# A change to a kernel

A Trainium2 kernel in Tile. Each change is traced through the code before it is run; then its result is given, and at the end why.

## The inputs

From the reference program:

~~~python
D_MODEL = 1024
BATCH = 1
SEQ = 1024
DEPTH = 2
DEC_BATCH = 8
DEC_SEQ = 1
PAST_LEN = 8192
PAGE_SIZE = 128
N_MIXERS = 2
N_RET_LAYERS = (DEPTH + 1) // 2
N_MLP_LAYERS = DEPTH // 2
RET_HEADS = 4
RET_DK = D_MODEL // RET_HEADS
RET_DV = 2 * RET_DK
RET_QKW = RET_HEADS * RET_DK
RET_VW = RET_HEADS * RET_DV
RET_CHUNK = 128
ROPE_BASE = 10000.0
MLP_WIDTH = 2 * D_MODEL
MLP_GROUPS = 8
MLP_GW = MLP_WIDTH // MLP_GROUPS
MLP_CHUNK = 128
ALPHA = (2 * DEPTH) ** 0.25
BETA = (8 * DEPTH) ** -0.25
LN_EPS = 1e-5
kernel_name = 'retnet_gmlp_interleaved_step'
_first_inputs = setup_inputs
_narrow_inputs = setup_inputs
~~~

The reference program's inputs, by name, type and shape:

~~~text
x_prompt: float32 [1, 1024, 1024]
x_sample: float32 [8, 1, 1024]
state_ret: float32 [1, 8, 4, 256, 512]
ln_gain: float32 [2, 1024]
ln_bias: float32 [2, 1024]
w_in_ret: float32 [1, 1024, 6144]
gn_gain_ret: float32 [1, 2048]
w_out_ret: float32 [1, 2048, 1024]
w_in_mlp: float32 [1, 1024, 6144]
ln_gain_mlp: float32 [1, 2048]
ln_bias_mlp: float32 [1, 2048]
w_spatial: float32 [1, 8, 128, 128]
b_spatial: float32 [1, 8, 128]
w_out_mlp: float32 [1, 2048, 1024]
~~~

## The kernel

This version passes the check below. Parts that the changes do not touch are left out, as marked.

~~~python
import math
from contextlib import ExitStack
import numpy as np
import concourse.bass as bass
import concourse.tile as tile
from concourse import mybir
from concourse._compat import with_exitstack
from concourse.masks import make_identity
F32 = mybir.dt.float32
F32R = mybir.dt.float32r
AF = mybir.ActivationFunctionType
ALU = mybir.AluOpType
PSUM = bass.MemoryType.PSUM
DRAM = bass.MemoryType.DRAM
D = 1024
SEQ = 1024
NB = 8
T = SEQ + NB
H = 4
DV = 512
KT = 8
TB = SEQ // 128
CH = 256
NCH = SEQ // CH
GR = 8
MW = 2048
PAST = 8192
# ... lines 28 to 34 stand in the diff
    nc = tc.nc
# ... lines 36 to 42 stand in the diff
    dram = ctx.enter_context(tc.tile_pool(name="dram", bufs=1, space=DRAM))
    def S(name, shape=(128, T), dt=F32):
        return big.tile(list(shape), dt, tag="s", name=name)
    def PS(name):
# ... lines 47 to 58 stand in the diff
    for _ in range(8):
        pe.transpose(warm[:, :128], ident, ident)
    mhalf = const.tile([128, 8], F32, name="mhalf")
    pool.memset(mhalf, -0.5)
    gneg = const.tile([128, 2 * H], F32, name="gneg")
    epsg = const.tile([128, 2 * H], F32, name="epsg")
    gng = const.tile([128, 16], F32, name="gng")
    bsp = const.tile([128, GR], F32, name="bsp")
    w00 = const.tile([NB, GR], F32, name="w00")
    b00 = const.tile([NB, GR], F32, name="b00")
    xd = const.tile([128, KT, 16], F32R, name="xd")
# ... lines 70 to 77 left out
    mdT = const.tile([128, 16, NB], F32, name="mdT")
    vst = const.tile([128, TB, GR, 6], F32, name="vst")
    vmv = const.tile([128, TB, 2], F32, name="vmv")
    vrs = const.tile([128, TB], F32, name="vrs")
# ... lines 82 to 87 left out
    gv_s = [dram.tile([128, TB, 256], F32, name=f"gv_s{g}") for g in range(GR)]
    y_s = [dram.tile([128, 4, SEQ], F32, name=f"y_s{q}") for q in range(4)]
    raw, W = {}, {}
    NP = a["w"].shape[0]
    def wload(p):
        if p >= NP:
            return
        for half in range(2):
            wload_half(p, half)
# ... lines 97 to 100 left out
    def wsplit(p, part, eng=dve):
        if p >= NP:
            return
        half, lo = divmod(part, 2)
        src = raw[p][half]
        if lo == 0:
            t = S(f"wh{p}_{half}", (128, 1024), F32R)
            act.copy(t, src)
            W.setdefault(p, []).append([t])
        else:
            t = S(f"wl{p}_{half}", (128, 1024), F32R)
# ... lines 112 to 118 stand in the diff
        for fn in todo:
            fn()
    def stream_step(p, g):
        run_later()
        if p in PAIRS:
            if g in (0, 2):
                wload(p + 2 + g // 2)
# ... lines 126 to 143 left out
        if 1 <= g <= 4 and p + 1 not in HOLD_SPLIT:
            wsplit(p + 1, g - 1)
    def wk(p, kt, n_kt_half, cols):
        half, k = divmod(kt, n_kt_half)
        hh, ll = W[p][half]
        return hh[:, k * cols:(k + 1) * cols], ll[:, k * cols:(k + 1) * cols]
    def fm_piece(p, xh, xl, evac, kt_outer=False, per_group=None):
        def one(ps, kt, blk, c):
# ... lines 152 to 158 stand in the diff
                per_group(kt)
                for c in range(3):
                    for b in range(2):
                        one(pss[c, b], kt, b, c)
            for c in range(3):
                evac(c, pss[c, 0], pss[c, 1])
            return
        for c in range(3):
# ... lines 167 to 175 left out
            evac(c, pss[0], pss[1])
    def tm_piece(p, xh, xl, xdec, evac, evac_dec, hook=None):
        n = 512 if p in PAIRS else 256
        def wt(kt):
            return wk(p + kt // 4, kt % 4, 2, 512) if p in PAIRS else wk(p, kt, 4, 256)
        for i in range(TB):
            stream_step(p, i)
            ps = PS(f"tm{p}_{i}")
# ... lines 184 to 190 stand in the diff
        ps = PS(f"tmd{p}")
        for kt in range(KT):
            wh, wl = wt(kt)
            mm(ps[:16, :n], xdec[:, kt, :], wh, kt == 0, False)
            mm(ps[:16, :n], xdec[:, kt, :], wl, False, kt == KT - 1)
        evac_dec(ps)
    def dec_fold(ps, n, name, then):
        t16 = small.tile([16, 512], F32, tag="t16", bufs=1, name=f"t16{name}")
# ... lines 199 to 202 left out
        def add():
            dve.tensor_tensor(r8[:, :n], t16[:8, :n], t8[:, :n], ALU.add)
            then(r8)
        later.append(add)
    def rstd_of(var, eps, np_, n, name):
        t = small.tile([128, 8], F32, tag="rs_t", name=f"rst{name}")
        r = small.tile([128, 8], F32, tag="rs_r", name=f"rsr{name}")
        if isinstance(eps, float):
            dve.tensor_scalar(t[:np_, :n], var, eps, None, ALU.add)
        else:
# ... lines 213 to 220 stand in the diff
    w0 = S("wr0_0", (128, 1024))
    w0h, w0l = S("wh0_0", (128, 1024), F32R), S("wl0_0", (128, 1024), F32R)
    raw[0], W[0] = [w0], [[w0h, w0l]]
    def xload(kt, k=1):
        xr[kt] = S(f"xr{kt}")
        for cs in cuts(T, k):
            sp.dma_start(xr[kt][:, cs], a["xT"][kt][:, cs])
    def w0load(kt):
        cs = slice(kt * 256, (kt + 1) * 256)
        sp.dma_start(w0[:, cs], a["w"][0, 0][:, cs])
    def w0split(kt):
        cs = slice(kt * 256, (kt + 1) * 256)
# ... lines 233 to 242 left out
    for kt in range(3, KT):
        xload(kt)
    cos, sin = S("cos"), S("sin")
    def xsplit(kt):
        if kt < 4:
# ... lines 248 to 255 stand in the diff
        if kt == 3:
            wload(1)
            sp.dma_start(cos, a["cos"])
            sp.dma_start(sin, a["sin"])
            sp.dma_start(gneg, a["gneg"])
            sp.dma_start(epsg, a["epsg"])
            sp.dma_start(gng, a["gng"])
            sp.dma_start(bsp, a["bsp"])
# ... lines 264 to 269 left out
    def rotary(p, h, is_k):
        st = {}
        def evac(c, p1, p2):
# ... lines 273 to 276 left out
            sl = slice(c * CW, (c + 1) * CW)
# ... lines 278 to 285 left out
            def dec():
                for b, t in enumerate((o1, o2)):
                    sp.dma_start(qk_s[h][:, 2 * is_k + b, :], t[:, :SEQ])
                    td = t[:, SEQ:T]
                    if is_k:
                        pool.tensor_scalar(kd_dec[:, h, b, :], td, 1.0 / 16.0, None, ALU.mult)
                    else:
                        pool.tensor_copy(qd_dec[:, h, b, :], td)
# ... lines 294 to 296 left out
        st = {}
        def evac(i, ps):
            if i % 2 == 0:
                st["t"] = S(f"v{p}_{i}", (128, 2, DV))
            t = st["t"]
            act.activation(t[:, i % 2, :], ps, AF.Copy, scale=gneg[:, 2 * h + i % 2:2 * h + i % 2 + 1])
            if i % 2 == 1:
                sp.dma_start(v_s[h][:, i - 1:i + 1, :], t)
        def dec(ps):
            dec_fold(ps, DV, f"v{p}", lambda r: sp.dma_start(vd_s[h], r))
        return evac, dec
    def g_evac(p, h, part):
        st = {}
        def evac(c, p1, p2):
            if c == 0:
                st["t"] = (S(f"g{p}_0"), S(f"g{p}_1"))
            sl = slice(c * CW, (c + 1) * CW)
            for b, ps in enumerate((p1, p2)):
                t = st["t"][b]
                act.activation(t[:, sl], ps[:, :CW], AF.Silu)
                if c == 2:
                    sp.dma_start(g_s[h][:, 2 * part + b, :], t[:, :SEQ])
                    act.copy(gd[:, 4 * h + 2 * part + b, :], t[:, SEQ:T])
# ... lines 320 to 354 left out
        hl = U[n]["hl"] = S(f"dhl{n}", (128, 2, DV), F32R)
# ... lines 356 to 361 left out
        hl = U.pop(n)["hl"]
# ... lines 363 to 375 left out
    def dec_norm(h):
        st = small.tile([128, 2, 6], F32, tag="st", bufs=4, name=f"dst{h}")
        mv = small.tile([128, 2, 2], F32, tag="mv", bufs=3, name=f"dmv{h}")
        ps = dec_ps.pop(h)[:NB, :]
        dve.bn_stats(st[:NB, 0, :], ps)
        dve.bn_aggr(mv[:NB, 0, :], st[:NB, 0, :])
        rs = rstd_of(mv[:NB, 0, 1:2], EPS, NB, 1, f"d{h}")
# ... lines 383 to 387 left out
    def dec_y(h, r):
        ps = PS(f"dyt{h}")
        for e in range(4):
            pe.transpose(ps[:, e * NB:(e + 1) * NB], r[:, e * 128:(e + 1) * 128], ident[:NB, :NB])
        for e in range(4):
            eb = 4 * h + e
            dve.tensor_scalar(ydT[:, eb, :], ps[:, e * NB:(e + 1) * NB], gng[:, eb:eb + 1], None, ALU.mult)
    def dec_gate():
# ... lines 396 to 402 stand in the diff
        if n >= NS:
            return
        h, c = divmod(n, NCH)
        r = R[n]
        r["qk"] = S(f"qk{n}", (128, 4, CH))
        r["v"] = S(f"vv{n}", (128, 2, DV))
        r["g"] = S(f"gg{n}", (128, 4, CH))
# ... lines 410 to 412 left out
    def r_split(n):
# ... lines 414 to 416 left out
        for k in ("qk", "v"):
            hh = S(f"{k}h{n}", (128, 1024), F32R)
            ll = S(f"{k}l{n}", (128, 1024), F32R)
            src = r[k].rearrange("p a b -> p (a b)")
# ... lines 421 to 428 left out
        ps = PS(f"kt{n}")
# ... lines 430 to 441 left out
        hh, ll = r["qkh"], r["qkl"]
# ... lines 443 to 498 left out
        sh, sl = r["s"]
# ... lines 500 to 503 left out
    def r_stat(n):
# ... lines 505 to 508 left out
        st = small.tile([128, 2, 6], F32, tag="st", bufs=4, name=f"st{n}")
# ... lines 510 to 515 left out
    def r_on(n):
# ... lines 517 to 519 left out
        rs = r["rs"]
# ... lines 521 to 523 left out
        for ib in range(2):
            act.activation(on[:, ib, :], r["o"][ib], AF.Identity, bias=nb[:, ib:ib + 1], scale=rs[:, ib:ib + 1])
        r["on"] = on
    def r_y(n):
        if n < 0:
            return
# ... lines 530 to 535 stand in the diff
                for ib in range(2):
                    pe.transpose(ps[:, e * CH + ib * 128:e * CH + (ib + 1) * 128],
# ... lines 538 to 544 stand in the diff
        def __init__(self, p0, ysrc, yload, ydec, xres, xdres, layer):
            self.p0, self.ysrc, self.yload, self.ydec = p0, ysrc, yload, ydec
            self.xres, self.xdres, self.layer = xres, xdres, layer
            self.st = {}
            self.pre, self.yhl, self.dps, self.L = {}, {}, [], {}
        def ysplit(self, q, t2):
            if q > 3:
                return
            src = self.ysrc(q, t2)
            hh = S(f"yh{self.p0}_{q}_{t2}", (128, 4, 256), F32R)
            ll = S(f"yl{self.p0}_{q}_{t2}", (128, 4, 256), F32R)
            act.copy(hh, src)
            (pool if t2 % 2 else dve).tensor_tensor(ll, src, f(hh), ALU.subtract)
            self.yhl[q, t2] = (hh, ll)
        def pre_load(self, tb):
            if tb < TB:
                t = self.pre[tb] = S(f"pre{self.p0}_{tb}", (128, D))
                sp.dma_start(t, self.xres[tb * 128:(tb + 1) * 128, :])
            elif tb == TB:
                t = self.pre[tb] = S(f"pred{self.p0}", (NB, D))
                sp.dma_start(t, self.xdres)
        def group(self, q, n, tb):
            pp = self.p0 + 2 * q + n
            ps = PS(f"op{pp}_{tb}")
            hh, ll = self.yhl[q, tb // 2]
            sl = slice((tb % 2) * 128, (tb % 2) * 128 + 128)
            for k in range(4):
                wh, wl = wk(pp, k, 2, 512)
                mm3(ps, hh[:, k, sl], ll[:, k, sl], wh, wl, k == 0, k == 3)
            dst = self.pre[tb][:, n * 512:(n + 1) * 512]
# ... lines 575 to 594 left out
                self.st[tb] = small.tile([128, 2, 6], F32, tag="st", bufs=4, name=f"lst{self.p0}_{tb}")
# ... lines 596 to 602 left out
        def ln_apply(self, tb, fin, cuts=1):
# ... lines 604 to 617 left out
        def run(self, fin, extra, last, early=None):
# ... lines 619 to 652 left out
            for tb in range(TB):
# ... lines 654 to 664 left out
                elif tb == TB - 1:
                    add = self.ln_apply(tb - 1, fin)
# ... lines 667 to 672 left out
                if tb == 2:
                    for i in range(2):
                        self.ln_half(TB, i)
                    self.ln_stats(TB)
                if tb == 3:
                    self.ln_apply(TB, fin)(pool)
    x1 = {"pend": []}
    x1d = const.tile([128, KT, 16], F32R, name="x1d")
# ... lines 681 to 710 stand in the diff
        if tb == 7:
            x1_transpose()
        if tb == 0:
            wload(32)
        if tb == 5:
            wload(33)
# ... lines 717 to 723 stand in the diff
            if p >= 5:
                if p == 5 and g == 0:
                    dec_load(0)
                if p in PAIRS:
                    if g % 2:
                        dec_step(2 * (p - 5) + g // 2)
                elif g in (1, 4):
# ... lines 731 to 739 left out
                    r_split(1)
        return hook
    p = 0
    for h in range(H):
# ... lines 744 to 751 stand in the diff
        ev, dec = v_evac(p, h)
        tm_piece(p, xh, xl, xd, ev, dec, hook=dhook(p))
        p += 2
    for h in range(H):
# ... lines 756 to 762 stand in the diff
        pool.affine_select(out=ms, in_=ms, pattern=[[1, ms.shape[-1]]], compare_op=ALU.is_ge, fill=0.0, base=0,
                           channel_multiplier=-1)
    r_pre(0)
    r_load(2)
    for n in range(NS):
        run_later()
# ... lines 769 to 786 left out
        if n == NS - 1:
            for t2 in range(4):
                outb.ysplit(0, t2)
            outb.pre_load(0)
            outb.pre_load(1)
    r_stat(NS - 1)
    r_on(NS - 1)
    def r_last(q, n, tb):
        if q == 0 and n == 0 and tb == 3:
# ... lines 796 to 829 stand in the diff
        dmv = small.tile([128, 2, 2], F32, tag="dmv4", bufs=1, name="vdmv")
        for i in range(4):
            dve.bn_stats(dst[:NB, i, :], vd[i // 2][:, (i % 2) * 512:(i % 2 + 1) * 512])
        dve.bn_aggr(dmv[:NB, 0, :], dst[:NB, :, :])
        VD["m"] = dmv
        drs = rstd_of(dmv[:NB, 0, 1:2], EPS, NB, 1, "vd")
        VD["r"] = small.tile([128, 8], F32, tag="drs4", bufs=1, name="vdrs")
        dve.tensor_copy(VD["r"][:NB, 0:1], drs[:NB, 0:1])
    def vd_load(i):
        gb = S(f"vdg{i}", (NB, 1024))
        bb = S(f"vdb{i}", (NB, 1024))
        sl = slice(i * 1024, (i + 1) * 1024)
        sp.dma_start(gb, a["mlng"][0, sl].partition_broadcast(NB))
        sp.dma_start(bb, a["mlnb"][0, sl].partition_broadcast(NB))
        VD[i] = (gb, bb)
    def vd_norm(i):
        gb, bb = VD[i]
        sl = slice(i * 1024, (i + 1) * 1024)
        t = vd[i]
        dve.scalar_tensor_tensor(t, t, VD["m"][:NB, 0, 0:1], gb, ALU.subtract, ALU.mult)
        dve.scalar_tensor_tensor(t, t, VD["r"][:NB, 0:1], bb, ALU.mult, ALU.add)
        sp.dma_start(o["mv"][:, sl], t)
        m = VD["d", i] = S(f"md{i}", (NB, 1024))
        for g in range(4):
            cs = slice(g * 256, (g + 1) * 256)
            gg = 4 * i + g
            dve.tensor_scalar(m[:, cs], t[:, cs], w00[:, gg:gg + 1], b00[:, gg:gg + 1], ALU.mult, ALU.add)
    def vd_tr(i):
        m = VD["d", i]
        ps = PS(f"md{i}")
        for k in range(8):
            pe.transpose(ps[:, k * NB:(k + 1) * NB], m[:, k * 128:(k + 1) * 128], ident[:NB, :NB])
        act.copy(mdT[:, 8 * i:8 * i + 8, :], ps[:, :8 * NB].rearrange("p (k t) -> p k t", k=8))
    y1d = const.tile([128, 16, 16], F32R, name="y1d")
    G = [dict() for _ in range(GR + 2)]
    def s_load(g):
        if g >= GR:
            return
        G[g]["v"] = []
        for half in range(2):
            t = S(f"lv{g}_{half}", (128, 4, 256))
            sp.dma_start(t, gv_s[g][:, half * 4:half * 4 + 4, :])
            G[g]["v"].append(t)
        gbw = S(f"gbw{g}", (128, 640))
        gt, bt, wr = gbw[:, 0:256], gbw[:, 256:512], gbw[:, 512:640]
        sp.dma_start(gt, a["mlng"][0, g * 256:(g + 1) * 256].partition_broadcast(128))
        sp.dma_start(bt, a["mlnb"][0, g * 256:(g + 1) * 256].partition_broadcast(128))
        sp.dma_start(wr, a["wsT"][g])
        G[g].update(gt=gt, bt=bt, wr=wr)
    def s_prep(g, part):
# ... lines 880 to 882 left out
        if part == 0:
# ... lines 884 to 887 left out
            wl = small.tile([128, 128], F32R, tag="wsl", name=f"wsl{g}")
# ... lines 889 to 892 left out
        half, sub = divmod(part, 2)
# ... lines 894 to 898 left out
        if sub == 1:
            hh = S(f"vh{g}_{half}", (128, 4, 256), F32R)
            ll = S(f"vl{g}_{half}", (128, 4, 256), F32R)
# ... lines 902 to 904 left out
    def s_mix(g):
        q = G[g]
        wh, wl = q["w"]
        q["m"] = []
        for half in range(2):
            hh, ll = q["vhl"][half]
            t = S(f"mx{g}_{half}", (128, 4, 256))
            for c in range(2):
                ps = PS(f"mx{g}_{half}_{c}")
                mm3(ps, wh, wl, hh[:, 2 * c:2 * c + 2, :], ll[:, 2 * c:2 * c + 2, :], True, True)
                act.activation(t[:, 2 * c:2 * c + 2, :], ps.rearrange("p (a b) -> p a b", a=2), AF.Identity,
                               bias=bsp[:, g:g + 1])
            q["m"].append(t)
# ... lines 918 to 945 stand in the diff
            return
# ... lines 947 to 1000 stand in the diff
    def fin_c(tb, t, cs):
        sp.dma_start(o["ys"] if tb == TB else o["yp"][tb * 128:(tb + 1) * 128, cs], t[:, cs] if tb < TB else t)
    outc.run(fin_c, lambda tb: None, True, last_y)
def _arrays(inp):
    c = np.ascontiguousarray
    x = np.asarray(inp["x_prompt"]).reshape(SEQ, D)
    xs = np.asarray(inp["x_sample"]).reshape(NB, D)
    xt = np.concatenate([x, xs], axis=0).T.reshape(KT, 128, T)
    def w_in(w):
        n = w.shape[1] // 256
        return w.reshape(2, 4, 128, n, 256).transpose(3, 0, 2, 1, 4).reshape(n, 2, 128, 1024)
    def w_out(w):
        return w.reshape(4, 2, 2, 128, 2, 512).transpose(0, 4, 1, 3, 2, 5).reshape(8, 2, 128, 1024)
# ... lines 1014 to 1019 stand in the diff
    order = []
    for h in range(H):
# ... lines 1022 to 1032 stand in the diff
    inv = np.power(10000.0, (-np.arange(half, dtype=np.float32) / np.float32(half)).astype(np.float64)).astype(np.float32)
    pos = np.concatenate([np.arange(SEQ), np.full(NB, PAST)]).astype(np.float32)
    ang = (pos[None, :] * inv[:, None]).astype(np.float32).astype(np.float64)
    j = np.arange(128, dtype=np.float64)
    gneg = np.zeros((128, 2 * H), np.float32)
    epsg = np.zeros((128, 2 * H), np.float32)
# ... lines 1039 to 1042 left out
    ws = np.asarray(inp["w_spatial"])[0]
    bs = np.asarray(inp["b_spatial"])[0]
    return {
# ... lines 1046 to 1049 left out
        "mlng": c(np.asarray(inp["ln_gain_mlp"])), "mlnb": c(np.asarray(inp["ln_bias_mlp"])),
        "ws": c(ws), "wsT": c(ws.transpose(0, 2, 1)), "bsr": c(bs), "bsp": c(bs.T),
        "cos": np.cos(ang).astype(np.float32), "sin": np.sin(ang).astype(np.float32),
        "gneg": gneg, "epsg": epsg,
    }
_OUT = {"yp": (SEQ, D), "ys": (NB, D), "rp": (H, 256, DV), "rs": (NB, H, 256, DV), "mv": (NB, MW)}
def kernel(**inputs):
# ... lines 1057 to 1063 stand in the diff
        retnet_gmlp_step(tc, a, o)
    r = run_bass_kernel_spmd(nc, [{"in_" + k: v for k, v in arrays.items()}], core_ids=[0]).results[0]
    return (r["out_yp"].reshape(1, SEQ, D), r["out_ys"].reshape(NB, 1, D), r["out_rp"].reshape(1, 1, H, 256, DV),
            r["out_rs"].reshape(1, NB, H, 256, DV), r["out_mv"].reshape(1, NB, 1, MW))
~~~

## The check

Each version is built for the chip and then run in the instruction-level simulator with its race detector on. The run must end, and the outputs must be finite and agree with the reference within bounds. A version can fail by a data race, a semaphore race, a deadlock, NaN or inf, wrong values, a read of memory that it has not written, or a refusal by the build. The simulator fills memory that was never written with NaN and refuses most reads of bytes that still belong to an earlier tile. Tile gives a tile its slot at its first write; tiles of one tag take their slots in the order in which the code first writes them, while other ready work may be reordered; a deadlock over slots is found when the kernel is built. The race detector takes semaphore waits and drains, with what follows from them, as order. Queue order serves between TensorE's matmuls and transposes, except in the row-tile case below; on another engine it does not order a compute instruction's write after an earlier compute instruction's read, whatever the distance. It also counts as data races, when nothing orders them, two engines on one PSUM bank and 32-partition quadrant, reads included; two matmuls from different row tiles of one tiling mode into one bank and quadrant; and two Pool instructions in which different Q7 cores both read or both write the same 16 partitions, the cores being counted from each operand's start partition. A wait on an engine's compute instruction covers its earlier compute instructions. Most reads of SBUF or PSUM bytes last written under another tensor's name are refused, padding included.

## Change 1, to the kernel above

~~~diff
--- before.py
+++ after.py
@@ -28,7 +28,8 @@
 ALPHA = 4.0 ** 0.25
 EPS = 1e-5
 CW = 344
-NSLOT = 31
+HT = T // 2
+NSLOT = 48
 GAMMA = [1.0 - 2.0 ** (-5.0 - h) for h in range(H)]
 @with_exitstack
 def retnet_gmlp_step(ctx: ExitStack, tc: tile.TileContext, a, o):
@@ -36,7 +37,6 @@
     act, dve, pool, pe, sp = nc.scalar, nc.vector, nc.gpsimd, nc.tensor, nc.sync
     ctx.enter_context(tc.manual_schedule())
     const = ctx.enter_context(tc.tile_pool(name="const", bufs=1))
-    xp = ctx.enter_context(tc.tile_pool(name="xp", bufs=2))
     big = ctx.enter_context(tc.tile_pool(name="big", bufs=NSLOT))
     small = ctx.enter_context(tc.tile_pool(name="small", bufs=2))
     psp = ctx.enter_context(tc.tile_pool(name="psp", bufs=8, space=PSUM))
@@ -47,12 +47,12 @@
         return psp.tile([128, 512], F32, tag="ps", name=name)
     def f(ap):
         return ap.bitcast(F32)
-    def mm(out, lhs, rhs, start, stop):
-        pe.matmul(out, lhs, rhs, start=start, stop=stop)
-    def mm3(out, lh, ll, rh, rl, start, stop):
-        mm(out, lh, rh, start, False)
-        mm(out, lh, rl, False, False)
-        mm(out, ll, rh, False, stop)
+    def mm(out, lhs, rhs, start, stop, skip=False):
+        pe.matmul(out, lhs, rhs, start=start, stop=stop, skip_group_check=skip)
+    def mm3(out, lh, ll, rh, rl, start, stop, skip=False):
+        mm(out, lh, rh, start, False, skip)
+        mm(out, lh, rl, False, False, skip)
+        mm(out, ll, rh, False, stop, skip)
     ident = const.tile([128, 128], F32, name="ident")
     make_identity(nc, ident)
     warm = psp.tile([128, 512], F32, tag="ps", name="warm")
@@ -112,7 +112,7 @@
             eng.tensor_tensor(t, src, f(W[p][half][0]), ALU.subtract)
             W[p][half].append(t)
     HOLD_LOAD, HOLD_SPLIT = (24, 25, 31, 32, 33, 63), (24, 31, 32, 63)
-    PAIRS = (2, 6, 10, 14, 34, 36, 38)
+    PAIRS = (2, 6, 10, 14)
     later = []
     def run_later():
         todo, later[:] = later[:], []
@@ -152,7 +152,7 @@
             wh, wl = wk(p, kt, 4, 256)
             wh, wl = wh[:, blk * 128:blk * 128 + 128], wl[:, blk * 128:blk * 128 + 128]
             sl = slice(c * CW, (c + 1) * CW)
-            mm3(ps[:, :CW], wh, wl, xh[:, kt, sl], xl[:, kt, sl], kt == 0, kt == KT - 1)
+            mm3(ps[:, :CW], wh, wl, xh[kt][:, sl], xl[kt][:, sl], kt == 0, kt == KT - 1)
         if kt_outer:
             pss = {(c, b): PS(f"fm{p}_{c}_{b}") for c in range(3) for b in range(2)}
             for kt in range(KT):
@@ -184,7 +184,7 @@
             sl = slice(i * 128, (i + 1) * 128)
             for kt in range(KT):
                 wh, wl = wt(kt)
-                mm3(ps[:, :n], xh[:, kt, sl], xl[:, kt, sl], wh, wl, kt == 0, kt == KT - 1)
+                mm3(ps[:, :n], xh[kt][:, sl], xl[kt][:, sl], wh, wl, kt == 0, kt == KT - 1)
             evac(i, ps)
             if hook:
                 hook(i)
@@ -213,8 +213,8 @@
             dve.tensor_tensor(t[:np_, :n], var, eps, ALU.add)
         pool.tensor_tensor(r[:np_, :n], t[:np_, :n], mhalf[:np_, :n], ALU.pow)
         return r
-    xh = xp.tile([128, KT, T], F32R, tag="x", name="xh")
-    xl = xp.tile([128, KT, T], F32R, tag="x", name="xl")
+    xh = [S(f"xh{kt}", (128, T), F32R) for kt in range(KT)]
+    xl = [S(f"xl{kt}", (128, T), F32R) for kt in range(KT)]
     xr = {}
     def cuts(n, k):
         return [slice(i * (n // k), (i + 1) * (n // k)) for i in range(k)]
@@ -248,8 +248,8 @@
             w0split(kt)
         eng = dve if kt % 2 == 0 or kt == 1 else pool
         for cs in cuts(T, 3 if kt == 0 else 1):
-            act.copy(xh[:, kt, cs], xr[kt][:, cs])
-            eng.tensor_tensor(xl[:, kt, cs], xr[kt][:, cs], f(xh[:, kt, cs]), ALU.subtract)
+            act.copy(xh[kt][:, cs], xr[kt][:, cs])
+            eng.tensor_tensor(xl[kt][:, cs], xr[kt][:, cs], f(xh[kt][:, cs]), ALU.subtract)
         if kt == 2:
             for part in (2, 3):
                 wsplit(0, part)
@@ -396,7 +396,7 @@
         dve.tensor_tensor(ydT, ydT, gd, ALU.mult)
         dve.tensor_copy(yd[:, :, 0:8], ydT)
         dve.tensor_tensor(yd[:, :, 8:16], ydT, f(yd[:, :, 0:8]), ALU.subtract)
-    yT, RC = [], {}
+    yT, RC = {}, {}
     NS = H * NCH
     R = [dict() for _ in range(NS + 3)]
     def r_load(n):
@@ -530,6 +530,7 @@
         h, c = divmod(n, NCH)
         r = R[n]
         on = r["on"]
+        yT[h, c] = S(f"yT{h}_{c}", (128, 4, CH))
         for ep in range(2):
             ps = PS(f"y{n}_{ep}")
             for e in range(2):
@@ -538,7 +539,7 @@
                                  on[:, ib, (2 * ep + e) * 128:(2 * ep + e + 1) * 128], ident)
             for e in range(2):
                 eb = 4 * h + 2 * ep + e
-                dve.scalar_tensor_tensor(yT[eb // 8][:, eb % 8, c * CH:(c + 1) * CH], ps[:, e * CH:(e + 1) * CH],
+                dve.scalar_tensor_tensor(yT[eb // 4, c][:, eb % 4, :], ps[:, e * CH:(e + 1) * CH],
                                          gng[:, eb:eb + 1], r["g"][:, 2 * ep + e, :], ALU.mult, ALU.mult)
         r.clear()
     class OutProj:
@@ -681,30 +682,66 @@
     def fin_b(tb, t, cs):
         sp.dma_start(x1_s[tb] if tb < TB else x1d_s, t)
         x1["pend"].append((tb, t))
+    X, XR = {}, {}
+    def x_cells(d, key, name, dt):
+        d[key] = [S(f"{name}_{kp}", (128, 2, HT), dt) for kp in range(2)]
+        return d[key]
+    def x_op(key, kt, sl):
+        hh, ll = X[key]
+        return hh[kt // 2][:, kt % 2, sl], ll[kt // 2][:, kt % 2, sl]
+    def x1_half(i):
+        for j in range(2):
+            x_cells(XR, (i, j), f"x1r{i}{j}", F32)
+            X[f"a{i}{j}"] = [[S(f"x1{n}{i}{j}_{kp}", (128, 2, HT), F32R) for kp in range(2)] for n in "hl"]
     def x1_transpose():
         tb, t = x1["pend"].pop(0)
-        if "h" not in x1:
-            x1["h"] = xp.tile([128, KT, T], F32R, tag="x", name="x1h")
-            x1["l"] = xp.tile([128, KT, T], F32R, tag="x", name="x1l")
+        if tb in (0, 4):
+            x1_half(tb // 4)
         if tb == TB:
             ps = PS("xtd")
             for k in range(KT):
                 pe.transpose(ps[:, k * NB:(k + 1) * NB], t[:, k * 128:(k + 1) * 128], ident[:NB, :NB])
             pk = ps[:, :KT * NB].rearrange("p (k t) -> p k t", k=KT)
-            act.copy(x1["h"][:, :, SEQ:T], pk)
-            dve.tensor_tensor(x1["l"][:, :, SEQ:T], pk, f(x1["h"][:, :, SEQ:T]), ALU.subtract)
-            dve.tensor_copy(x1d[:, :, 0:8], f(x1["h"][:, :, SEQ:T]))
-            dve.tensor_copy(x1d[:, :, 8:16], f(x1["l"][:, :, SEQ:T]))
-            return
-        for half in range(2):
-            ps = PS(f"xt{tb}_{half}")
+            xdr = x1["d"] = small.tile([128, KT, NB], F32, tag="xdr", bufs=1, name="xdr")
+            act.copy(xdr, pk)
+            act.copy(x1d[:, :, 0:8], pk)
+            dve.tensor_tensor(x1d[:, :, 8:16], pk, f(x1d[:, :, 0:8]), ALU.subtract)
+            return
+        i, col = tb // 4, (tb % 4) * 128
+        sl = slice(col, col + 128)
+        for j in range(2):
+            ps = PS(f"xt{tb}_{j}")
             for k in range(4):
-                pe.transpose(ps[:, k * 128:(k + 1) * 128], t[:, (half * 4 + k) * 128:(half * 4 + k + 1) * 128], ident)
-            sl = slice(tb * 128, (tb + 1) * 128)
-            k4 = slice(half * 4, half * 4 + 4)
-            p4 = ps.rearrange("p (k t) -> p k t", k=4)
-            act.copy(x1["h"][:, k4, sl], p4)
-            dve.tensor_tensor(x1["l"][:, k4, sl], p4, f(x1["h"][:, k4, sl]), ALU.subtract)
+                pe.transpose(ps[:, k * 128:(k + 1) * 128], t[:, (j * 4 + k) * 128:(j * 4 + k + 1) * 128], ident)
+            hh, ll = X[f"a{i}{j}"]
+            for kp in range(2):
+                p2 = ps[:, kp * 256:kp * 256 + 256].rearrange("p (k t) -> p k t", k=2)
+                act.copy(hh[kp][:, :, sl], p2)
+                dve.tensor_tensor(ll[kp][:, :, sl], p2, f(hh[kp][:, :, sl]), ALU.subtract)
+                act.copy(XR[i, j][kp][:, :, sl], p2)
+    def x1_dec(i):
+        sl, ds = slice(HT - 4, HT), slice(4 * i, 4 * i + 4)
+        for j in range(2):
+            for kp in range(2):
+                k2 = slice(4 * j + 2 * kp, 4 * j + 2 * kp + 2)
+                pool.tensor_copy(XR[i, j][kp][:, :, sl], x1["d"][:, k2, ds])
+                if (i, j) != (1, 0):
+                    hh, ll = X[f"a{i}{j}"]
+                    pool.tensor_copy(hh[kp][:, :, sl], f(x1d[:, k2, ds]))
+                    pool.tensor_copy(ll[kp][:, :, sl], f(x1d[:, k2, 8 + 4 * i:12 + 4 * i]))
+    def x1_sum(key, part):
+        kp, sub = divmod(part, 2)
+        dst, in0, in1, op = {"s1": ((1, 0), (1, 0), (1, 1), ALU.add), "s2": ((1, 0), (1, 0), (0, 0), ALU.subtract),
+                             "s3": ((0, 0), (1, 1), (1, 0), ALU.subtract),
+                             "s4": ((0, 1), (0, 1), (1, 0), ALU.subtract)}[key]
+        if part == 0:
+            X[key] = [[S(f"x{key}{n}_{k}", (128, 2, HT), F32R) for k in range(2)] for n in "hl"]
+        r = XR[dst][kp]
+        if sub == 0:
+            dve.tensor_tensor(r, XR[in0][kp], XR[in1][kp], op)
+            act.copy(X[key][0][kp], r)
+        else:
+            dve.tensor_tensor(X[key][1][kp], r, f(X[key][0][kp]), ALU.subtract)
     def extra_b(tb):
         if tb >= 3:
             x1_transpose()
@@ -717,7 +754,7 @@
         if 2 <= tb <= 5:
             wsplit(32, tb - 2, eng=pool)
     def ysrc_b(q, t2):
-        return yT[q // 2][:, (q % 2) * 4:(q % 2) * 4 + 4, t2 * 256:(t2 + 1) * 256]
+        return yT.pop((q, t2))
     outb = OutProj(24, ysrc_b, lambda q, t2: None, yd, a["x"], a["xs"], 0)
     def dhook(p):
         def hook(g):
@@ -744,8 +781,9 @@
         for which in range(2):
             if p == 0:
                 fm_piece(p, xh, xl, rotary(p, h, which), kt_outer=True, per_group=xsplit)
-                dve.tensor_copy(xd[:, :, 0:8], f(xh[:, :, SEQ:T]))
-                dve.tensor_copy(xd[:, :, 8:16], f(xl[:, :, SEQ:T]))
+                for kt in range(KT):
+                    dve.tensor_copy(xd[:, kt, 0:8], f(xh[kt][:, SEQ:T]))
+                    dve.tensor_copy(xd[:, kt, 8:16], f(xl[kt][:, SEQ:T]))
             else:
                 fm_piece(p, xh, xl, rotary(p, h, which), per_group=dhook(p))
             p += 1
@@ -756,7 +794,6 @@
         for part in range(2):
             fm_piece(p, xh, xl, g_evac(p, h, part), per_group=dhook(p))
             p += 1
-    yT.extend(xp.tile([128, KT, T], F32, tag="x", name=f"yT{i}") for i in range(2))
     mask = RC["mask"] = S("mask", (128, 384))
     pool.memset(mask, 1.0)
     for ms in (mask[:, :CH], mask[:, CH:]):
@@ -796,34 +833,244 @@
             r_y(NS - 1)
     outb.run(fin_b, extra_b, False, r_last)
     vd = [S(f"vd{i}", (NB, 1024)) for i in range(2)]
-    def gv_evac(g, ng):
-        st = {}
-        n = 4 // ng
-        def evac(i, ps):
-            if i % n == 0:
-                st["t"] = S(f"gv{g}_{i}", (128, n, ng, 256))
-            t = st["t"]
-            act.activation(t[:, i % n], ps[:, :ng * 256].rearrange("p (a b) -> p a b", a=ng), AF.Gelu)
-            for k in range(ng):
-                dve.bn_stats(vst[:, i, g + k, :], t[:, i % n, k, :])
-            if i % n == n - 1:
-                for k in range(ng):
-                    sp.dma_start(gv_s[g + k][:, i - n + 1:i + 1, :], t[:, :, k, :])
+    def gv_dec(g, w):
         def dec(ps):
-            w = ng * 256
             dec_fold(ps, w, f"gv{g}", lambda r: act.activation(
                 vd[g // 4][:, (g % 4) * 256:(g % 4) * 256 + w], r[:, :w], AF.Gelu))
-        return evac, dec
-    def hook_x1(i):
-        if i in (1, 2, 4):
+        return dec
+    def gv_evac(g):
+        st = {}
+        def evac(i, ps):
+            if i % 4 == 0:
+                st["t"] = S(f"gv{g}_{i}", (128, 4, 256))
+            t = st["t"]
+            act.activation(t[:, i % 4], ps[:, :256], AF.Gelu)
+            dve.bn_stats(vst[:, i, g, :], t[:, i % 4, :])
+            if i % 4 == 3:
+                sp.dma_start(gv_s[g][:, i - 3:i + 1, :], t)
+        return evac
+    def tm_plain(p, g, hook):
+        evac = gv_evac(g)
+        for i in range(TB):
+            hook(i)
+            ps = PS(f"tm{p}_{i}")
+            for kt in range(KT):
+                xs = x_op(f"a{i // 4}{kt // 4}", kt % 4, slice((i % 4) * 128, (i % 4) * 128 + 128))
+                mm3(ps[:, :256], *xs, *wk(p, kt, 4, 256), kt == 0, kt == KT - 1)
+            evac(i, ps)
+            run_later()
+        ps = PS(f"tmd{p}")
+        for kt in range(KT):
+            for n, w in enumerate(wk(p, kt, 4, 256)):
+                mm(ps[:16, :256], x1d[:, kt, :], w, kt == 0 and n == 0, kt == KT - 1 and n == 1)
+        gv_dec(g, 256)(ps)
+    PRODUCTS = ("p5", "p1", "p3", "p6", "p2", "p7", "p4")
+    XKEY = {"p5": "s1", "p1": "a00", "p3": "s4", "p6": "s2", "p2": "a01", "p7": "s3", "p4": "a11"}
+    OUT = {"p5": (1, 1), "p1": (0, 0), "p3": (0, 1), "p6": (0, 1), "p2": (0, 0), "p7": (1, 1), "p4": (1, 0)}
+    BANK = {"p5": "c", "p3": "c", "p2": "b", "p1": "a", "p6": "a", "p7": "a", "p4": "a"}
+    def products(units):
+        seq = []
+        for n, u in enumerate(units):
+            own = [(u, k) for k in PRODUCTS]
+            if n:
+                seq.insert(len(seq) - 1, own.pop(0))
+            seq += own
+        return seq
+    class Unit:
+        FIRST = ("p5", "p1", "p2")
+        def __init__(self, p, n):
+            self.p, self.n, self.ps, self.op, self.q = p, n, {}, {}, {}
+        def low(self, k, src):
+            h, l = self.op[k]
+            dve.tensor_tensor(l, src, f(h), ALU.subtract)
+    class TmUnit(Unit):
+        STEPS, PARTS = 4, ((0,), (1,), (2,), ())
+        def load(self):
+            self.b = {}
+            for j, n in ((0, 1), (0, 0), (1, 1), (1, 0)):
+                t = self.b[j, n] = S(f"wr{self.p}_{j}{n}", (128, 1024))
+                sp.dma_start(t, a["w"][self.p + n, j])
+        def prep(self, k, part):
+            b = self.b
+            if part == 0:
+                if k == "p5":
+                    b["t1"] = S(f"wt{self.p}_1", (128, 1024))
+                    dve.tensor_tensor(b["t1"], b[0, 1], b[0, 0], ALU.subtract)
+                if k == "p3":
+                    b["t3"] = S(f"wt{self.p}_3", (128, 1024))
+                    dve.tensor_tensor(b["t3"], b[1, 1], b[0, 1], ALU.subtract)
+                if k == "p6":
+                    dve.tensor_tensor(b[0, 1], b[1, 1], b["t1"], ALU.subtract)
+                if k == "p4":
+                    dve.tensor_tensor(b[1, 0], b[1, 0], b[0, 1], ALU.subtract)
+            src = b[{"p5": "t1", "p1": (0, 0), "p3": (1, 1), "p6": (0, 1), "p2": (1, 0), "p7": "t3", "p4": (1, 0)}[k]]
+            if part == 1:
+                self.op[k] = [S(f"w{n}{self.p}_{k}", (128, 1024), F32R) for n in "hl"]
+                act.copy(self.op[k][0], src)
+            if part == 2:
+                self.low(k, src)
+        def step(self, k, i):
+            ch, first = BANK[k], k in self.FIRST
+            if first and i % 2 == 0:
+                self.ps[ch, i // 2] = PS(f"tm{self.p}{ch}_{i // 2}")
+            ps = self.ps[ch, i // 2]
+            wh, wl = self.op[k]
+            sl = slice(i * 128, i * 128 + 128)
+            out = ps[:, (i % 2) * 256:(i % 2) * 256 + 256]
+            for kt in range(4):
+                ws = slice(kt * 256, kt * 256 + 256)
+                mm3(out, *x_op(XKEY[k], kt, sl), wh[:, ws], wl[:, ws], first and kt == 0 and i % 2 == 0, kt == 3,
+                    skip=not first or i % 2 == 1)
+            if i % 2:
+                self.evac(k, i // 2, ps)
+            if i == 3:
+                self.dec(k)
+        def cell(self, i, n):
+            if (i, n) not in self.q:
+                self.q[i, n] = S(f"gv{self.n}_{i}{n}", (128, 4, 256))
+            return self.q[i, n]
+        def evac(self, k, h, ps):
+            i, n = OUT[k]
+            t = self.cell(i, n)[:, 2 * h:2 * h + 2, :]
+            p2 = ps.rearrange("p (a b) -> p a b", a=2)
+            if k in ("p5", "p1", "p3"):
+                act.copy(t, p2)
+                return
+            if k == "p4":
+                act.activation(t, p2, AF.Gelu)
+            else:
+                dve.tensor_tensor(t, t, p2, ALU.add)
+            if h == 1:
+                later.append(lambda: self.out(i, n, k != "p4"))
+        def out(self, i, n, gelu):
+            t = self.cell(i, n)
+            if gelu:
+                act.activation(t, t, AF.Gelu)
+            def stats():
+                for b in range(4):
+                    dve.bn_stats(vst[:, 4 * i + b, self.n + n, :], t[:, b, :])
+                sp.dma_start(gv_s[self.n + n][:, 4 * i:4 * i + 4, :], t)
+            later.append(stats)
+        def dec(self, k):
+            where = {"p5": ((0, 1),), "p1": ((0, 0), (0, 1)), "p3": ((1, 1),), "p2": ((1, 0),)}.get(k, ())
+            if k == "p5":
+                self.dps = PS(f"tmd{self.p}")
+            for j, n in where:
+                out = self.dps[:16, n * 256:n * 256 + 256]
+                start = k == "p5"
+                for kt in range(4):
+                    ws = slice(kt * 256, kt * 256 + 256)
+                    for m, w in enumerate(self.op[k]):
+                        mm(out, x1d[:, 4 * j + kt, :], w[:, ws], start and kt == 0 and m == 0,
+                           kt == 3 and m == 1, skip=not start)
+            if k == "p2":
+                gv_dec(self.n, 512)(self.dps)
+    class FmUnit(Unit):
+        STEPS, PARTS = 2, ((0, 1), (2, 3))
+        BY_DMA = ("p5", "p6", "p7", "p4")
+        def load(self):
+            self.b = {}
+            for j in range(2):
+                t = S(f"wr{self.p}_{j}", (128, 2, 512))
+                sp.dma_start(t, a["w"][self.p, j])
+                for n in range(2):
+                    self.b[j, n] = t[:, n, :]
+        def prep(self, k, part):
+            b = self.b
+            if part == 0:
+                if k == "p5":
+                    t = S(f"wt{self.p}_1", (128, 2, 512))
+                    b["t1"], b["t3"] = t[:, 0, :], t[:, 1, :]
+                    dve.tensor_tensor(b["t1"], b[0, 1], b[0, 0], ALU.subtract)
+                    dve.tensor_tensor(b["t3"], b[1, 1], b[0, 1], ALU.subtract)
+                if k == "p6":
+                    dve.tensor_tensor(b[0, 1], b[1, 1], b["t1"], ALU.subtract)
+                if k == "p4":
+                    dve.tensor_tensor(b[1, 0], b[1, 0], b[0, 1], ALU.subtract)
+            src = b[{"p5": "t1", "p1": (0, 0), "p3": (1, 1), "p6": (0, 1), "p2": (1, 0), "p7": "t3", "p4": (1, 0)}[k]]
+            if part == 1:
+                t = S(f"w{self.p}_{k}", (128, 2, 512), F32R)
+                self.op[k] = t[:, 0, :], t[:, 1, :]
+                act.copy(t[:, 0, :], src)
+            if part == 2:
+                if k in self.BY_DMA:
+                    act.mul(self.op[k][1], src, -1.0)
+                else:
+                    self.low(k, src)
+            if part == 3 and k in self.BY_DMA:
+                pool.dma_start(self.op[k][1], src, accum_op=ALU.add)
+        def step(self, k, c):
+            ch, first = BANK[k], k in self.FIRST
+            if first:
+                self.ps[ch, c] = PS(f"fm{self.p}{ch}_{c}")
+            ps = self.ps[ch, c][:, :258]
+            wh, wl = self.op[k]
+            sl = slice(c * 258, c * 258 + 258)
+            for kt in range(4):
+                ws = slice(kt * 128, kt * 128 + 128)
+                mm3(ps, wh[:, ws], wl[:, ws], *x_op(XKEY[k], kt, sl), first and kt == 0, kt == 3, skip=not first)
+            i, n = OUT[k]
+            if k == "p5":
+                if c == 0:
+                    self.q = [S(f"{s}{self.n}") for s in "us"]
+            t = self.q[n][:, i * HT + c * 258:i * HT + c * 258 + 258]
+            if k in ("p5", "p1", "p3"):
+                act.copy(t, ps)
+            elif k == "p4":
+                act.activation(t, ps, AF.Gelu)
+            else:
+                dve.tensor_tensor(t, t, ps, ALU.add)
+            if c == 1:
+                u, s = self.q
+                if k == "p7" and self.n % 2:
+                    later.append(lambda: act.activation(s, s, AF.Silu))
+                if k == "p4":
+                    def out():
+                        act.activation(u[:, :HT], u[:, :HT], AF.Gelu)
+                        if self.n % 2 == 0:
+                            act.activation(s, s, AF.Silu)
+                        later.append(lambda: dve.tensor_tensor(u, u, s, ALU.mult))
+                    later.append(out)
+    def hook_x1(s):
+        if s in (1, 2, 4):
             x1_transpose()
-    for g, ng in ((0, 1), (1, 1), (2, 2), (4, 2), (6, 2)):
-        ev, dec = gv_evac(g, ng)
-        tm_piece(32 + g, x1["h"], x1["l"], x1d, ev, dec, hook=hook_x1 if g == 0 else None)
-    for tb in range(TB):
-        dve.bn_aggr(vmv[:, tb, :], vst[:, tb, :, :])
-    rs = rstd_of(vmv[:, :, 1], EPS, 128, 8, "v")
-    dve.tensor_copy(vrs, rs)
+        if s == 5:
+            x1_dec(0)
+            x1_dec(1)
+        if 6 <= s < 14:
+            e = s - 6
+            for part in (2 * (e % 2), 2 * (e % 2) + 1):
+                x1_sum(("s1", "s2", "s3", "s4")[e // 2], part)
+        if 1 <= s <= 4:
+            wsplit(33, s - 1)
+    tms = [TmUnit(34 + 2 * m, 2 + 2 * m) for m in range(3)]
+    fms = [FmUnit(40 + fb, fb) for fb in range(2 * GR)]
+    LEAD, LOAD = 8, 16
+    seq = products(tms + fms)
+    first, at, n = {}, {}, 16
+    for u, k in seq:
+        first[u, k] = n
+        n += u.STEPS
+    for (u, k), n in first.items():
+        if k == "p5":
+            at.setdefault(n - LOAD, []).append(u.load)
+        for m, parts in enumerate(u.PARTS):
+            for part in parts:
+                at.setdefault(n - LEAD + m, []).append(lambda u=u, k=k, part=part: u.prep(k, part))
+    def before(s):
+        run_later()
+        for fn in at.pop(s, ()):
+            fn()
+    def hook_plain(s):
+        before(s)
+        hook_x1(s)
+    for g in range(2):
+        tm_plain(32 + g, g, lambda i, g=g: hook_plain(8 * g + i))
+    def v_stats():
+        for tb in range(TB):
+            dve.bn_aggr(vmv[:, tb, :], vst[:, tb, :, :])
+        rs = rstd_of(vmv[:, :, 1], EPS, 128, 8, "v")
+        later.append(lambda: later.append(lambda: dve.tensor_copy(vrs, rs)))
     VD = {}
     def vd_stats():
         dst = small.tile([128, 4, 6], F32, tag="dst4", bufs=1, name="vdst")
@@ -918,28 +1165,21 @@
     def s_y(g, blk):
         q = G[g]
         fb = 2 * g + blk
-        ug = q["u"][blk]
+        ug = fms[fb].q[0]
         for half in range(2):
             ps = PS(f"yt{g}_{blk}_{half}")
             for k in range(4):
                 pe.transpose(ps[:, k * 128:(k + 1) * 128], q["m"][half][:, k, blk * 128:(blk + 1) * 128], ident)
             if half == 0:
-                q["yt"] = S(f"yy{g}_{blk}", (128, 1024))
-            y = q["yt"]
-            dve.tensor_tensor(y[:, half * 512:(half + 1) * 512], ps, ug[:, half * 512:(half + 1) * 512], ALU.mult)
-        sp.dma_start(y_s[fb // 4][:, fb % 4, :], q["yt"])
+                y = q["yt"] = S(f"yy{g}_{blk}", (128, 1024))
+            dve.tensor_tensor(y[:, half * 512:(half + 1) * 512], ps, ug[:, half * HT:half * HT + 512], ALU.mult)
+        sp.dma_start(y_s[fb // 4][:, fb % 4, :], y)
         t = small.tile([128, NB], F32, tag="ydt", name=f"ydt{fb}")
-        dve.tensor_tensor(t, mdT[:, fb, :], ug[:, SEQ:T], ALU.mult)
+        ugd = ug.rearrange("p (i t) -> p i t", i=2)[:, :, 512:HT]
+        dve.tensor_tensor(t.rearrange("p (i t) -> p i t", i=2), mdT[:, fb, :].rearrange("p (i t) -> p i t", i=2), ugd,
+                          ALU.mult)
         dve.tensor_copy(y1d[:, fb, 0:8], t)
         dve.tensor_tensor(y1d[:, fb, 8:16], t, f(y1d[:, fb, 0:8]), ALU.subtract)
-    def ug_evac(g, func, key):
-        def evac(c, p1, p2):
-            if c == 0:
-                G[g][key] = (S(f"{key}{g}_0"), S(f"{key}{g}_1"))
-            sl = slice(c * CW, (c + 1) * CW)
-            for b, ps in enumerate((p1, p2)):
-                act.activation(G[g][key][b][:, sl], ps[:, :CW], func)
-        return evac
     YC = {}
     def yload_c(q, t2):
         if q > 3:
@@ -947,54 +1187,73 @@
         t = YC[q, t2] = S(f"ly{q}_{t2}", (128, 4, 256))
         sp.dma_start(t, y_s[q][:, :, t2 * 256:(t2 + 1) * 256])
     outc = OutProj(56, lambda q, t2: YC.pop((q, t2)), yload_c, y1d, x1_s.rearrange("t p d -> (t p) d"), x1d_s, 1)
-    s_load(0)
-    for g in range(GR):
-        def hook_u(i, g=g):
-            if g == 0:
-                if 2 <= i <= 5:
-                    s_prep(0, i - 2)
-                if i == 5:
-                    s_load(1)
-            else:
-                if i == 0:
+    def hook_c2(fb, o):
+        g, odd = divmod(fb, 2)
+        if fb == 0:
+            if o == 0:
+                s_load(0)
+            if o == 2:
+                vd_load(0)
+            if o == 4:
+                vd_stats()
+                vd_load(1)
+            if o == 8:
+                v_stats()
+            if o in (7, 9):
+                vd_norm((o - 7) // 2)
+            if o == 12:
+                vd_tr(0)
+            if o == 14:
+                vd_tr(1)
+        if g == 0:
+            if fb == 0 and o in (11, 13, 15):
+                s_prep(0, (o - 11) // 2)
+            if (fb, o) == (1, 1):
+                s_prep(0, 3)
+            if (fb, o) == (1, 3):
+                s_mix(0)
+                s_load(1)
+            if odd and o in (6, 8, 10, 12):
+                s_prep(1, (o - 6) // 2)
+        else:
+            if not odd:
+                if o == 2:
+                    s_mix(g)
+                if o == 3:
                     s_load(g + 1)
-                if g == 1 and i == 1:
-                    vd_tr(0)
-                    vd_tr(1)
-                if i == 3:
-                    s_y(g - 1, 0)
-                if i == 5:
-                    s_y(g - 1, 1)
-                    G[g - 1].clear()
-        def hook_g(i, g=g):
-            if i == 0:
-                s_mix(g)
-            if g == 0:
-                if i == 0:
-                    vd_load(0)
-                    vd_load(1)
-                if i == 1:
-                    vd_stats()
-                if i in (3, 4):
-                    vd_norm(i - 3)
-            if g < GR - 1:
-                if i >= 2:
-                    s_prep(g + 1, i - 2)
-            else:
-                if i in (0, 2):
-                    yload_c(0, i)
-                    yload_c(0, i + 1)
-                if i in (1, 3):
-                    outc.ysplit(0, i - 1)
-                    outc.ysplit(0, i)
-                if i == 4:
-                    outc.pre_load(0)
-                    outc.pre_load(1)
-        fm_piece(40 + 2 * g, x1["h"], x1["l"], ug_evac(g, AF.Gelu, "u"), per_group=hook_u)
-        fm_piece(41 + 2 * g, x1["h"], x1["l"], ug_evac(g, AF.Silu, "s"), per_group=hook_g)
-        for b in range(2):
-            u, s_ = G[g]["u"][b], G[g]["s"][b]
-            pool.tensor_tensor(u, u, s_, ALU.mult)
+                if o in (8, 11):
+                    s_prep(g + 1, (o - 8) // 3)
+            elif o in (2, 5):
+                s_prep(g + 1, 2 + (o - 2) // 3)
+        if o == 7 and fb:
+            s_y((fb - 1) // 2, (fb - 1) % 2)
+        if fb == 2 * GR - 1:
+            if o == 4:
+                wload(56)
+            if o in (6, 7, 8, 9):
+                wsplit(56, o - 6)
+                yload_c(0, o - 6)
+            if o == 10:
+                wload(57)
+            if 10 <= o < 14:
+                outc.ysplit(0, o - 10)
+            if o == 13:
+                outc.pre_load(0)
+                outc.pre_load(1)
+    period = {}
+    for fb in range(2 * GR):
+        end = first[fms[fb + 1], "p5"] if fb + 1 < 2 * GR else first[fms[fb], "p5"] + 18
+        for s in range(first[fms[fb], "p5"], end):
+            period[s] = fb, s - first[fms[fb], "p5"]
+    for u, k in seq:
+        for i in range(u.STEPS):
+            s = first[u, k] + i
+            before(s)
+            if s in period:
+                hook_c2(*period[s])
+            u.step(k, i)
+    for _ in range(4):
+        run_later()
     def last_y(q, n, tb):
         if q == 0 and n == 0 and tb in (2, 4):
             s_y(GR - 1, tb // 2 - 1)
@@ -1014,6 +1273,9 @@
     def w_pair(w):
         n = w.shape[1] // 512
         return w.reshape(2, 2, 2, 128, n, 512).transpose(4, 0, 1, 3, 2, 5).reshape(2 * n, 2, 128, 1024)
+    def w_both(u, g):
+        w = np.stack([u.reshape(2, 4, 128, 16, 128), g.reshape(2, 4, 128, 16, 128)])
+        return w.transpose(4, 1, 3, 0, 2, 5).reshape(16, 2, 128, 1024)
     a0 = w_in(np.asarray(inp["w_in_ret"])[0])
     q, k, g = a0[0:4], a0[4:8], a0[16:24]
     v = w_pair(np.asarray(inp["w_in_ret"])[0][:, 2 * D:2 * D + MW])
@@ -1022,11 +1284,10 @@
         order += [q[h], k[h], v[2 * h], v[2 * h + 1]]
     order += list(g)
     a1 = w_in(np.asarray(inp["w_in_mlp"])[0])
-    u, v, g = a1[0:8], a1[8:16], a1[16:24]
+    v = a1[8:16]
     order += list(w_out(np.asarray(inp["w_out_ret"])[0]))
-    order += list(v[:2]) + list(w_pair(np.asarray(inp["w_in_mlp"])[0][:, MW + 512:2 * MW]))
-    for i in range(8):
-        order += [u[i], g[i]]
+    order += list(v)
+    order += list(w_both(np.asarray(inp["w_in_mlp"])[0][:, :MW], np.asarray(inp["w_in_mlp"])[0][:, 2 * MW:]))
     order += list(w_out(np.asarray(inp["w_out_mlp"])[0]))
     w = np.stack(order)
     half = 128
@@ -1057,7 +1318,7 @@
     import concourse.bacc as bacc
     from concourse.bass_utils import run_bass_kernel_spmd
     arrays = _arrays(inputs)
-    nc = bacc.Bacc("TRN2", target_bir_lowering=False, num_devices=1)
+    nc = bacc.Bacc("TRN2", target_bir_lowering=False, num_devices=1, dynamic_dma_scratch_size=4096)
     a = {k: nc.dram_tensor("in_" + k, v.shape, F32, kind="ExternalInput").ap() for k, v in arrays.items()}
     o = {k: nc.dram_tensor("out_" + k, s, F32, kind="ExternalOutput").ap() for k, s in _OUT.items()}
     with tile.TileContext(nc) as tc:
~~~

### Trace

1. The hunks, in order:
   - NSLOT goes from 31 to 48, and pool `xp` goes; HT = 516.
   - `mm`/`mm3` gain `skip`; PAIRS shrinks.
   - `xh`/`xl` become lists of `S` tiles.
   - `yT` becomes a dict of tiles.
   - x1 becomes half cells `X`/`XR`, with `x1_dec` and `x1_sum`.
   - gMLP pieces 34 to 55 become seven-product units (TmUnit, FmUnit) with prep queues `at` and `later`, and an accumulating Pool DMA.
   - `s_y` reads `fms[fb].q[0]`; hooks are retimed.
   - `w_both` packs the weights; DMA scratch is 4096.

2. Space. A slot is 1032·4 = 4128 bytes. Before: 31 slots plus two `xp` tiles of 8·4128, which makes 47 slots. After: 48, plus `xdr` of 256 bytes, so growth is 4384 bytes. The Trainium skill's SBUF page gives 16 KiB for the descriptor scratch; 4096 returns 12288 bytes. It fits.

3. Algebra. `x1_sum` in place: (1,0) becomes S1 = a10+a11, then S2 = S1−a00. (0,0) becomes a11−S2 = a00−a10 = S3, and (0,1) becomes a01−S2 = S4. Weights: t1 = b01−b00, t3 = b11−b01, T2 = b11−t1 in b01, and b10−T2 for p4. t3 is built before p6 overwrites b01, and p2's low half reads b10 before p4 changes it. Bank c: p5 is copied to C11, p5+p3 to C01. Bank a: p1 to C00, p1+p6 added to C01, +p7 added to C11, +p4 gives C10. Bank b: p2 added to C00. All four are right.

4. PSUM bits. TM puts two 256-column blocks in one bank: `first and kt == 0 and i % 2 == 0`. Does block 1 lose anything? The start on block 0 clears the whole bank; block 1 has no start, finds clear bits and overwrites. p3, p6, p7 and p4 carry no start and find set bits, so they add. An evacuation between them does not alter bits, as the PSUM page of the Trainium skill says. In the decode bank, p5 starts on columns 256–511, p1 overwrites 0–255 and adds to 256–511; sums give x0·b00+x1·b10 and x0·b01+x1·b11.

5. Banks at a crowded place: fb=2, o=2, `s_mix(1)` before unit 1's p4. Live: a0, a1 of unit 1 and c0, c1 of unit 2. Four are left for the mix tiles, each evacuated in turn; slots come from a free pool. At o=7: two c, two a, two `yt`. No shortage.

6. Unwritten reads. Decode columns 512..515 of XR are written for all (i, j) by `x1_dec` at s=5; sums start at s=6. High/low cells skip (1,0), but `a10` appears in no XKEY entry, and `tm_plain` reads only columns below 512. Block 7 is transposed by the ninth pop at s=4, ahead of the read at i=7. `xdr` is written with the sample block, before s=5.

7. Slots, s=12–13. Cells a: 16, s1–s3: 12, s4 coming: 4, XR left (1,0) and (0,1): 4, falling as each kp ends. W33: 4; TM34: four loads, t1, two p5 halves = 7; vd0 1; gv 1. At s=13, with p1's high half and both s4 cells for kp=1 placed: X 32, XR 2, W33 4, unit 8, vd and gv 2, total 48. It just fits, and XR (1,0) is free before the last low half.

8. Slots, first FM unit, o=6. X 28; `lv`, `gbw` 3; vd 2; `vdg`/`vdb` 4; loads of units 0 and 1, 4; `wt` 1; ops p1, p3, p6, p2 and then p7, 5; s0 1; last TM cell 1; then u0. That is 50. Is it a cycle? The waiters are ACT writes: p7's copy, then u0. What frees slots: `stats` of the TM cell on DVE and its SP DMA at o=7, and the two subtract/multiply steps of `vd_norm(0)`, which end `vdg0`/`vdb0`. Their inputs (the p4 evacuation at o=5, `vd_stats` at o=4) precede the blocked copy, and they make no earlier first write. They can proceed as other ready work; the third freed slot brings 50 under 48. A delay, not a cycle, on these rules.

9. Slots, steady FM, odd fb, o=5: X 28, mx 2, split v 4, lv and gbw 2, load 2, wt 1, ops 5, u, s and the previous u 3: 47. TM steady at B+13: 28 + loads 4 + 3 + ops 6 + cells 3 + vd 2 = 46. Both within 48.

10. The accumulating DMA: `act.mul(self.op[k][1], src, -1.0)` then `pool.dma_start(..., accum_op=ALU.add)`. Value: src − round(src), the same low part as a subtraction. The Trainium skill's DMA page puts accumulation and cast on GpSimd, which issues it, and warns that nothing holds the destination's bytes. The only other accesses are the earlier ACT write and later matmuls, tracked by tile. Does the source change underneath? T2 in b01 is not rewritten, `t3` ends there, and b10 is only rewritten before p4.

11. FmUnit load: `t` is (128, 2, 512), the source row (128, 1024): equal bytes and order, 1024 = s·512 + kt·128 + column, as `w_both` packs. Whether the builder asks for equal ranks is not printed.

12. Timing of readers. `v_stats` at o=8 follows the last `stats` at o=7; `vrs` is copied at o=10, `s_prep` starts at o=11. u0's product with s0 is traced at fb=1, o=5; `s_y(0,0)` is at o=7. `mdT` is done at o=14. Decode columns of `ug`: halves of 516, 512..515 each, token order i, t: matches `x1_dec`. `s_y(7,0)` is run at fb=15 and again in `last_y`: the same values again, harmless. `y_s[0]` is loaded at o=6..9 of fb=15, long after it was written.

13. `yT.pop((q, t2))`: h = q, c = t2, tile (128, 4, 256), as `ysplit` expects. Piece count stays 24 for the middle block, so 56 is still the output projection.

14. Weighing: no order, index or value fault was established. The riskiest accesses are the slot-bound writes in step 8, closed by DVE releases that do not depend on the blocked ACT writes, and the accumulating DMA, closed by tile tracking. The left-out `run` lines and the builder's treatment of the DMA shapes stay unproved. The forecast is a pass.

Verdict before the run: it passes the check (chance of passing: 64 in 100).

### Result

The version passed the check.

## Why change 1 passed

A near version read memory that it had not written, or went out of bounds:

~~~text
RuntimeError: Attempt to read data for sbuf tensor vst_103 (id: 22) accessed memory that's partially uninitialized
~~~

From that version to this one:

~~~diff
--- before.py
+++ after.py
@@ -1198,18 +1198,18 @@
                 vd_stats()
                 vd_load(1)
-            if o == 6:
+            if o == 8:
                 v_stats()
             if o in (7, 9):
                 vd_norm((o - 7) // 2)
-            if o == 11:
+            if o == 12:
                 vd_tr(0)
-            if o == 13:
+            if o == 14:
                 vd_tr(1)
         if g == 0:
-            if fb == 0 and o in (8, 10, 12):
-                s_prep(0, (o - 8) // 2)
-            if (fb, o) == (1, 0):
+            if fb == 0 and o in (11, 13, 15):
+                s_prep(0, (o - 11) // 2)
+            if (fb, o) == (1, 1):
                 s_prep(0, 3)
-            if (fb, o) == (1, 2):
+            if (fb, o) == (1, 3):
                 s_mix(0)
                 s_load(1)
~~~

The easiest place to break is `vst`. `v_stats` runs `dve.bn_aggr(vmv[:, tb, :], vst[:, tb, :, :])`, which reads all eight groups of a row block, and the last of them is written late.

`products` inserts `p5` of the first FmUnit before `p4` of the last TmUnit. With `o` counted from that `p5`, `p4` takes o=2 to 5. At o=5 its `evac` queues `self.out`. `run_later` runs that at o=6, and `out` queues `stats` again, so `bn_stats` for `vst[:, 4..7, 6, :]` is traced at o=7.

The near version called `v_stats` at o=6, inside `hook_c2`, one step too early. The last group of row blocks 4 to 7 had not been written, which matches "vst_103 ... partially uninitialized". In this version `if o == 8:` comes after o=7.

The deferral then continues. `vrs` is copied two `run_later` passes after `v_stats`, at o=10, so `s_prep` moves to `o in (11, 13, 15)`. Leaving it at o=8 would have traced it before that copy (not run). Part 3 at `(1, 1)` and `s_mix(0)` at `(1, 3)` keep their order.

The deciding rule comes from the code (when a queued function runs) and from the message (unwritten bytes may as a rule not be read).

On a chip. No chip run of this version is shown, and a pass in the simulator leaves that open.

The trace in hindsight. The forecast was right. Step 12 decided it: last `stats` at o=7, `v_stats` at o=8, `vrs` at o=10, `s_prep` from o=11, all confirmed.

Step 9 is false. "load 2" should be 4: at odd fb, o=5, the unit's own two loads live until `p4`'s prep at o=8, and the next unit's two were loaded at o=−2, so "47" is 49. "ops 6" at B+13 should be 5, since `p2`'s low half is first written at B+14. "vd 2" beside "loads 4" should be 1, since `vd[1]` is first written after `p2` of the second TmUnit, the last one whose successor loads four tiles. So "46" is 44.

The pass shows that neither this 49 nor step 8's 50 becomes a slot cycle, and that the builder accepts the differing ranks of step 11. Step 6 leaned on the left-out `run` lines for the number of pops.

To carry over. When work is deferred through a queue whose functions queue further functions, count the passes from the last producer's step and check that an aggregating read of the whole buffer is traced after the final one.
